# A change to a kernel

A Trainium2 kernel in Tile for eight cores. Each change is traced through the code before it is run; then its result is given, and at the end why.

## The inputs

From the reference program:

~~~python
D_MODEL = 1024
BATCH = 1
SEQ = 1024
DEPTH = 1
N_META = 16
D_CONV = D_MODEL
CONV_WIDTH = 31
N_HEADS = 8
HEAD_DIM = 128
N_KV_HEADS = 2
N_IDX_HEADS = 8
IDX_DIM = 64
TOPK_MAX = 256
D_FF = 2816
FFN_CONV_WIDTH = 3
ROPE_THETA = 10000.0
Q_BLOCK = 128
EPS = 1e-6
META_BONUS = 1e30
COLS = (
    2 * D_CONV,
    N_HEADS * HEAD_DIM,
    N_KV_HEADS * HEAD_DIM,
    N_KV_HEADS * HEAD_DIM,
    N_IDX_HEADS * IDX_DIM,
    IDX_DIM,
    N_IDX_HEADS,
    2 * D_MODEL,
)
D_IN_PROJ = sum(COLS)
kernel_name = "hybrid_conformer_dsa_gated_block"
_drawn_inputs = setup_float32
def setup_float32(seed: int = 0) -> dict:
    key = jax.random.key(0)
    ks = jax.random.split(key, 20)
    f32 = jnp.float32
    def nrm(k, shape, scale):
        return jax.random.normal(k, shape, f32) * scale
    def gain(k, shape):
        return 1.0 + 0.05 * jax.random.normal(k, shape, f32)
    return {
        "x": jax.random.normal(ks[0], (BATCH, SEQ, D_MODEL), f32),
        "meta_tokens": nrm(ks[1], (N_META, D_MODEL), 1.0),
        "mix_norm_g": gain(ks[2], (DEPTH, D_MODEL)),
        "w_in": nrm(ks[3], (DEPTH, D_MODEL, D_IN_PROJ), D_MODEL ** -0.5),
        "conv_ln_g": gain(ks[4], (DEPTH, D_CONV)),
        "conv_ln_b": nrm(ks[5], (DEPTH, D_CONV), 0.01),
        "conv_dw_w": nrm(ks[6], (DEPTH, CONV_WIDTH, D_CONV), CONV_WIDTH ** -0.5),
        "conv_dw_b": nrm(ks[7], (DEPTH, D_CONV), 0.01),
        "conv_pw_out": nrm(ks[8], (DEPTH, D_CONV, D_MODEL), D_CONV ** -0.5),
        "attn_w_o": nrm(ks[9], (DEPTH, N_HEADS * HEAD_DIM, D_MODEL), (N_HEADS * HEAD_DIM) ** -0.5),
        "w_merge_out": nrm(ks[10], (DEPTH, D_MODEL, D_MODEL), D_MODEL ** -0.5),
        "ffn_norm_g": gain(ks[11], (DEPTH, D_MODEL)),
        "ffn_up": nrm(ks[12], (DEPTH, D_MODEL, 2 * D_FF), D_MODEL ** -0.5),
        "ffn_dw_w": nrm(ks[13], (DEPTH, FFN_CONV_WIDTH, 2 * D_FF), FFN_CONV_WIDTH ** -0.5),
        "ffn_dw_b": nrm(ks[14], (DEPTH, 2 * D_FF), 0.01),
        "ffn_down": nrm(ks[15], (DEPTH, D_FF, D_MODEL), D_FF ** -0.5),
        "final_norm_g": gain(ks[16], (D_MODEL,)),
    }
def setup_float32(seed=0):
    import zlib
    import numpy as np
    out = dict(_drawn_inputs(seed))
    spreads = {}
    factors = {'conv_ln_g': 2.789, 'conv_ln_b': 8.0, 'conv_dw_b': 8.0, 'ffn_dw_b': 8.0}
    for name, (base, spread) in spreads.items():
        noise = np.random.default_rng([zlib.crc32(name.encode()), seed]).standard_normal(out[name].shape)
        drawn = base * np.exp(spread * noise) if base else spread * noise
        out[name] = __import__('jax').numpy.asarray(drawn.astype(out[name].dtype))
    for name, factor in factors.items():
        out[name] = (out[name] * factor).astype(out[name].dtype)
    return out
def setup_inputs():
    return {k: jnp.asarray(v).astype(jnp.bfloat16) for k, v in setup_float32(0).items()}
~~~

## The kernel

This version passes the check below. Parts that the changes do not touch are left out, as marked.

~~~python
import numpy as np
import ml_dtypes
from concourse import mybir
import concourse.bass as bass
AF = mybir.ActivationFunctionType
ALU = mybir.AluOpType
AX = mybir.AxisListType
F32 = mybir.dt.float32
BF = mybir.dt.bfloat16
GROUPS = [list(range(8))]
AXES = ("core_a", "core_b", "hbm")
D = 1024
S = 1024
NM = 16
DFF = 2816
EPS = 1e-6
NEG = -1e30
NB = 9
NW = 6
NE = 8
HEAT0 = 9
TOPK = 256
def input_shard_spec():
    return {
        "x": (None, AXES, None),
        "conv_dw_w": (None, None, AXES),
        "conv_dw_b": (None, AXES),
    }
def _bf(a):
    return np.ascontiguousarray(np.asarray(a, np.float32).astype(ml_dtypes.bfloat16))
# ... lines 31 to 50 left out
    cs = []
# ... lines 52 to 74 left out
    big = n > kk
# ... lines 76 to 82 left out
def kernel(tc, ins, outs):
    nc = tc.nc
    T = {k: nc.inline_tensor(v, name="tab_" + k) for k, v in _tables().items()}
    w_in = ins["w_in"][0]
    def kview(w):
        return w.rearrange("(k p) c -> p k c", p=128)
    from contextlib import ExitStack
    with ExitStack() as es:
        P = es.enter_context(tc.sbuf_pool(name="pers", bufs=1))
        W = es.enter_context(tc.sbuf_pool(name="wts", bufs=NW))
        PS = es.enter_context(tc.psum_pool(name="ps", bufs=1))
        es_e = ExitStack()
        E = es_e.enter_context(tc.sbuf_pool(name="early", bufs=1))
        L = es_e.enter_context(tc.sbuf_pool(name="late", bufs=1))
        def b1(dt=F32):
            return PS.tile([128, 512 if dt == F32 else 1024], dt, tag="b1", bufs=4, name="b1")
        def b2():
            return PS.tile([128, 1024], F32, tag="b2", bufs=2, name="b2")
        KEEP = {"mats", "ft", "dwT", "gfb", "ki_all", "kv_all", "hT_all", "ga_rx", "gb_rx", "c_rx", "hb_rx",
                "sTb", "h3", "fo", "fs", "warm", "sel", "hb_tx", "vA", "lnh", "xT", "kTm", "vm"}
        LATE = {"csq", "ls", "zc", "zT", "mb", "qT", "vb", "osb", "oT", "mix", "att", "ssq", "sT", "sg2", "rs", "lmeta",
                "qm", "ml", "m8", "mp", "mpT", "pm", "pmT"}
        def SYNC():
            return mybir.DependencyInfo(mybir.DependencyClass.Sync, mybir.DependencyReason.DATA)
        def follow(later, earlier):
            tc.add_manual_dep(later.ins, earlier.ins.name,
                              mybir.DependencyInfo(mybir.DependencyClass.NoSync, mybir.DependencyReason.DATA),
                              reason="issue order")
        def pt(shape, dt, name):
            return (P if name in KEEP else L if name in LATE else E).tile(shape, dt, name=name)
        mm = nc.tensor.matmul
        V, A, G = nc.vector, nc.scalar, nc.gpsimd
        ET = mybir.EngineType
        es_m = ExitStack()
        es_m.enter_context(tc.manual_schedule(engines={ET.PE, ET.SP, ET.Pool}))
        big = []
        def load(dst, src, lag=2, dep=None):
            i = nc.sync.dma_start(out=dst, in_=src)
            if len(big) >= lag:
                tc.add_manual_dep(i.ins, big[-lag].ins.name, SYNC(), reason="pace")
            if dep is not None:
                tc.add_manual_dep(i.ins, dep.ins.name, SYNC(), reason="order")
            big.append(i)
        def wtile(shape, pool=None, tag="w", bufs=None):
            t = (pool or W).tile([128, 4096], BF, tag=tag, name="w", **({"bufs": bufs} if bufs else {}))
            n = int(np.prod(shape[1:]))
            v = t[:, 0:n]
            if len(shape) == 3:
                return v.rearrange("p (a b) -> p a b", a=shape[1])
            return v.rearrange("p (a b c) -> p a b c", a=shape[1], b=shape[2])
        wi = kview(w_in)
        xo = pt([128, D], BF, "xo")
        xm = pt([16, D], BF, "xm")
        nc.sync.dma_start(out=xo[:], in_=ins["x"][0])
        w_qi = E.tile([128, 8, 584], BF, tag="bg", name="w_qi")
        nc.sync.dma_start(out=w_qi[:, :, 512:584], in_=wi[:, :, 4096:4168])
        for i in range(2):
            nc.sync.dma_start(out=w_qi[:, 4 * i:4 * i + 4, 0:512], in_=wi[:, 4 * i:4 * i + 4, 3584:4096])
        mats = pt([128, 6, 128], BF, "mats")
        A.dma_start(out=mats[:], in_=T["mats"][:, :, :])
        ident, rotq, roti, ones, rep = (mats[:, i, :] for i in range(5))
        delta = mats[:, 5, 0:32]
        ft = pt([128, 64], F32, "ft")
        A.dma_start(out=ft[:], in_=T["f"][:, :])
        pid_a = nc.scalar.partition_id()
        cs = pt([128, 4, 144], BF, "cs")
        A.dma_start(out=cs[:, :, 16:144], in_=T["cs"][:, :, bass.ds(pid_a * 128 + 16, 128)])
        vecA = pt([32, 128], BF, "vecA")
        vecG = pt([8, 128], BF, "vecG")
        vecB = pt([128, 2, 128], BF, "vecB")
        dummy = E.tile([128, 512], BF, tag="xs", bufs=2, name="dummy")
        V.memset(dummy[:], 0.5)
        qz = pt([128, 8, 128], BF, "qz")
        V.memset(qz[:], 0.0)
        def heat(n, w=512):
            ps = b1()
            for _ in range(n):
                mm(ps[:, 0:w], lhsT=dummy[:, 0:128], rhs=dummy[:, 0:w], start=True, stop=True)
        def rows(v):
            return v.flatten().rearrange("(r c) -> r c", c=128)
# ... lines 163 to 174 left out
        wk4 = E.tile([128, 512], BF, tag="sg", bufs=2, name="wk4")
        V.memset(wk4[0:36, :], 0.0)
        wk4 = wk4[:].rearrange("v (g p c) -> v g p c", g=4, p=4)
        brow = E.tile([128, 512], BF, tag="sa", bufs=2, name="brow")
        for p in range(4):
            nc.sync.dma_start(out=wk4[5 - p:36 - p, :, p, :],
                              in_=ins["conv_dw_w"][0].rearrange("k (g c) -> k g c", g=4))
        for p in range(4):
            nc.sync.dma_start(out=brow[0:1, :].rearrange("o (g p c) -> o g p c", g=4, p=4)[:, :, p, :],
                              in_=ins["conv_dw_b"][:, :].rearrange("o (g c) -> o g c", g=4))
        pid = nc.sync.partition_id()
        w_kv = wtile([128, 8, 512])
        w_tp = pt([128, 8, 4, 128], BF, "w_tp")
        TPC = (0, 1024, 4168, 5192)
        def load_tp(i, dep=None):
            load(w_tp[:, :, i, :], wi[:, :, bass.ds(pid * 128 + TPC[i], 128)], dep=dep)
        w_q = [wtile([128, 8, 512]) for _ in range(2)]
        ki_all = pt([128, 8, 128], BF, "ki_all")
        kv_all = pt([128, 8, 512], BF, "kv_all")
        hT_all = pt([128, 8, 8, 128], BF, "hT_all")
        ga_rx = pt([128, 8, 130], BF, "ga_rx")
        gb_rx = pt([128, 8, 130], BF, "gb_rx")
        c_rx = pt([128, 8, 130], BF, "c_rx")
        hb_rx = pt([128, 8, 2, 16], BF, "hb_rx")
        fa = hT_all[:].rearrange("p r k c -> p r (k c)")
        cc = es.enter_context(tc.collective(
            replica_groups=GROUPS,
            shared_outs=[ki_all[:], kv_all[:], hT_all[:], ga_rx[:], gb_rx[:], c_rx[:], hb_rx[:]],
            sems=9))
        incs = {}
        def send(i, dst, src, **kw):
            incs[i] = cc.remote_dma_broadcast_einops(dst, src, remote_sem=cc.sems[i], **kw)
        def recv(i, dst):
            cc.wait_inc(cc.sems[i], incs[i], acquire=[dst])
        warm = pt([128, 2], F32, "warm")
        V.memset(warm[:], 1.0)
        A.activation(warm[:, 0:1], warm[:, 1:2], AF.Abs_reciprocal_sqrt)
        vA = pt([128, 32], F32, "vA")
        hT = pt([128, 8, 144], BF, "hT")
        xT = pt([128, 8, 130], BF, "xT")
        ss = pt([128, 8], F32, "ss")
        junk = [E.tile([128, 1072], BF, tag="s2", bufs=4, name="junk")[:, 0:D] for _ in range(2)]
        hh = [E.tile([128, 1072], BF, tag="s2", bufs=4, name="hh")[:, 0:D] for _ in range(2)]
        A.activation(junk[0][:], xo[:], AF.Square, accum_out=ss[:, 0:1])
        A.activation(ss[:, 2:3], ss[:, 0:1], AF.Abs_reciprocal_sqrt, scale=1.0 / D, bias=ft[:, 28:29])
        V.tensor_scalar(hh[0][:], xo[:], ss[:, 2:3], None, ALU.mult)
        heat(HEAT0)
        tp = b1(BF)
        gmix = pt([128, 8], F32, "gmix")[:]
        nc.tensor.transpose(tp[:, 0:8], vecG[:], ident[0:8, 0:8])
        V.tensor_copy(gmix, tp[:, 0:8])
        for half in range(2):
            tp = b1(BF)
            for k in range(4):
                kk = 4 * half + k
                nc.tensor.transpose(tp[:, k * 128:k * 128 + 128], hh[0][:, kk * 128:kk * 128 + 128], ident)
            V.tensor_tensor(hT[:, 4 * half:4 * half + 4, 16:144], tp[:, 0:512].rearrange("p (k n) -> p k n", k=4),
                            gmix[:, 4 * half:4 * half + 4].unsqueeze(2).to_broadcast([128, 4, 128]), ALU.mult)
        hT_own = pt([128, 8, 128], BF, "hT_own")
        heat(2)
        def rope(ps, reps, fin):
            m = reps * 128
            xs = E.tile([128, 512], BF, tag="xs", bufs=2, name="xs")
            A.copy(xs[:, 0:m], ps)
            yield
            rp = b1()
            mm(rp[:, 0:m], lhsT=roti, rhs=xs[:, 0:m], start=True, stop=True)
            t1 = E.tile([128, 512], BF, tag="t1", bufs=2, name="t1")
            t2 = E.tile([128, 512], BF, tag="t2", bufs=2, name="t2")
            def v3(a):
                return a[:, 0:m].rearrange("p (r n) -> p r n", r=reps)
            cb = cs[:, 2, 16:144].unsqueeze(1).to_broadcast([128, reps, 128])
            sb = cs[:, 3, 16:144].unsqueeze(1).to_broadcast([128, reps, 128])
            V.tensor_tensor(v3(t1), v3(xs), cb, ALU.mult)
            V.tensor_tensor(v3(t2), v3(rp), sb, ALU.mult)
            yield fin(v3(t1), v3(t2))
        def rope_p(ps, n, w, c0, out):
            m = n * w
            xs = E.tile([128, 512], BF, tag="xs", bufs=2, name="xs")
            A.copy(xs[:, 0:m], ps)
            yield
            rp = b1()
            mm(rp[:, 0:m], lhsT=rotq, rhs=xs[:, 0:m], start=True, stop=True)
            t1 = E.tile([128, 512], BF, tag="t1", bufs=2, name="t1")
            t2 = E.tile([128, 512], BF, tag="t2", bufs=2, name="t2")
            A.copy(t2[:, 0:m], rp[:, 0:m])
            def v3(a):
                return a[:, 0:m].rearrange("p (r n) -> p r n", r=n)
            cb = cs[:, 0, c0:c0 + w].unsqueeze(1).to_broadcast([128, n, w])
            sb = cs[:, 1, c0:c0 + w].unsqueeze(1).to_broadcast([128, n, w])
            G.tensor_tensor(v3(t1), v3(xs), cb, ALU.mult)
            G.tensor_tensor(v3(t2), v3(t2), sb, ALU.mult)
            G.tensor_tensor(out, v3(t1), v3(t2), ALU.add)
            yield
        ki_own = pt([128, 128], BF, "ki_own")
        ps = b1()
        for k in range(8):
            for i in range(2):
                mm(ps[64 * i:64 * i + 64, 0:128], lhsT=w_qi[:, k, 512:576], rhs=hT[:, k, 16:144],
                   start=k == 0, stop=k == 7, skip_group_check=True)
        r_ki = rope(ps[:, 0:128], 1,
                    lambda a, b: V.tensor_tensor(ki_own[:].unsqueeze(1), a, b, ALU.add))
        next(r_ki)
        ps = b1()
        for t in range(4):
            for k in range(8):
                mm(ps[:, t * 128:t * 128 + 128], lhsT=w_qi[:, k, t * 128:t * 128 + 128], rhs=hT[:, k, 16:144],
                   start=k == 0, stop=k == 7)
            if t == 0:
                ki_done = next(r_ki)
                send(0, ki_all[:], ki_own[:], repeat="R p f -> S p R f")
                G.tensor_copy(hT_own[:], hT[:, :, 16:144])
                send(2, hT_all[:], hT_own[:], repeat="R p k f -> S p R k f")
        A.activation(junk[1][0:16, :], xm[:], AF.Square, accum_out=ss[0:16, 4:5])
        A.activation(ss[0:16, 6:7], ss[0:16, 4:5], AF.Abs_reciprocal_sqrt, scale=1.0 / D, bias=ft[0:16, 28:29])
        V.tensor_scalar(hh[1][0:16, :], xm[:], ss[0:16, 6:7], None, ALU.mult)
        def qfin(a, b):
            for i in range(2):
                V.tensor_tensor(qz[64 * i:64 * i + 64, i:8:2, :], a[64 * i:64 * i + 64], b[64 * i:64 * i + 64], ALU.add)
        r_qi = rope(ps[:], 4, qfin)
        next(r_qi)
        widx = pt([128, 8], F32, "widx")
        pw_ = b1()
        for k in range(8):
            mm(pw_[:, 0:8], lhsT=hT[:, k, 16:144], rhs=w_qi[:, k, 576:584], start=k == 0, stop=k == 7)
        tp = b1(BF)
        nc.tensor.transpose(tp[:, 0:32], vecA[:], ident[0:32, 0:32])
        next(r_qi)
        V.tensor_copy(widx[:], pw_[:, 0:8])
        V.tensor_copy(vA[:], tp[:, 0:32])
        dgw = pt([128, 8, 128], BF, "dgw")
        for h in range(8):
            V.tensor_scalar(dgw[:, h, :], ident, widx[:, h:h + 1], None, ALU.mult)
        gffn = vA[:, 8:16]
        lnh = pt([128, 16], F32, "lnh")
        V.tensor_scalar(lnh[:], vA[:, 16:32], 0.5, None, ALU.mult)
        tp = b1(BF)
        for g in range(4):
            nc.tensor.transpose(tp[:, 36 * g:36 * g + 36], wk4[0:36, g, :, :].rearrange("v p c -> v (p c)"),
                                ident[0:36, 0:36])
        w4 = pt([128, 4, 36], BF, "w4")
        V.tensor_scalar(w4[:], tp[:, 0:144].rearrange("p (g v) -> p g v", g=4), 0.5, None, ALU.mult)
        Dg = E.tile([128, 8, 584], BF, tag="bg", name="Dg")[:].rearrange("p a b -> p (a b)")[:, 0:4 * 36 * 32]
        Dg = Dg.rearrange("p (g v c) -> p g v c", g=4, v=36)
        def build_D(g):
            G.tensor_tensor(Dg[:, g], w4[:, g, :].unsqueeze(2).to_broadcast([128, 36, 32]),
                            delta.unsqueeze(1).to_broadcast([128, 36, 32]), ALU.mult)
        tp = b1(BF)
        for k in range(8):
            nc.tensor.transpose(tp[:, k * 128:k * 128 + 128], xo[:, k * 128:k * 128 + 128], ident)
        A.copy(xT[:, :, 2:130], tp[:].rearrange("p (k n) -> p k n", k=8))
        tp = b1(BF)
        for k in range(8):
            nc.tensor.transpose(tp[:, k * 16:k * 16 + 16], hh[1][0:16, k * 128:k * 128 + 128], ident[0:16, 0:16])
        V.tensor_tensor(hT[:, :, 0:16], tp[:, 0:128].rearrange("p (k n) -> p k n", k=8),
                        gmix.unsqueeze(2).to_broadcast([128, 8, 16]), ALU.mult)
        tp = b1(BF)
# ... lines 332 to 336 left out
        for i in range(2):
            nc.tensor.transpose(tp[:, 88 * i:88 * i + 88], vecB[0:88, i, :], ident[0:88, 0:88])
        A.copy(dwT[:], tp[:, 0:176])
        cm = pt([128, 1024], BF, "cm")
        nc.sync.dma_start(out=cm[:], in_=T["cm"][:, bass.ds(1024 - pid * 128, 1024)])
        rowt = pt([128, 16], F32, "rowt")
        nc.sync.dma_start(out=rowt[:], in_=T["row"][:, bass.ds(pid, 1), :].rearrange("p a b -> p (a b)"))
        vis = L.tile([128, 1024], BF, tag="pe", bufs=2, name="vis")
        load(w_kv, wi[:, :, 3072:3584], dep=ki_done)
        load_tp(1)
        load_tp(0)
        load_tp(2)
        load_tp(3)
        for i in range(2):
            load(w_q[i], wi[:, :, 2048 + 512 * i:2560 + 512 * i])
        G.tensor_scalar(vis[:], cm[:], -1.0, None, ALU.is_ge)
        build_D(0)
        recv(0, ki_all[:])
        acc = b2()
        rr = {}
        def dots(h):
            r = rr[h] = E.tile([128, 1072], BF, tag="s2", bufs=4, name="relu")[:, 0:1024]
            for i in range(2):
                dp = b1()
                mm(dp[:], lhsT=qz[:, h, :], rhs=ki_all[:, 4 * i:4 * i + 4, :], start=True, stop=True)
                if i == 0:
                    A.activation(r[:, 0:512], dp[:], AF.Relu)
                else:
                    V.tensor_scalar(r[:, 512:1024], dp[:], 0.0, None, ALU.max)
        def wsum(h):
            for i in range(2):
                mm(acc[:, 512 * i:512 * i + 512], lhsT=dgw[:, h, :], rhs=rr[h][:, 512 * i:512 * i + 512],
                   start=h == 0, stop=h == 7)
        for g in range(1, 4):
            build_D(g)
        dots(0)
        for h in range(1, 8):
            dots(h)
            wsum(h - 1)
        wsum(7)
        kv_own = pt([128, 512], BF, "kv_own")
        kTm = pt([128, 2, 16], BF, "kTm")
        kfull = pt([128, 2, 144], BF, "kfull")
        ps = b1()
        for g in range(2):
            for k in range(8):
                mm(ps[:, g * 144:g * 144 + 144], lhsT=w_kv[:, k, g * 128:g * 128 + 128], rhs=hT[:, k, :],
                   start=k == 0, stop=k == 7)
        r_k = rope_p(ps[:, 0:288], 2, 144, 0, kfull[:])
        next(r_k)
        ps2 = b1()
        for k in range(8):
            mm(ps2[:, 0:256], lhsT=hT[:, k, 16:144], rhs=w_kv[:, k, 256:512], start=k == 0, stop=k == 7)
        next(r_k)
        A.copy(kv_own[:, 256:512], ps2[:, 0:256])
        G.tensor_copy(kv_own[:, 0:256].rearrange("p (g n) -> p g n", g=2), kfull[:, :, 16:144])
        vm = pt([16, 256], BF, "vm")
        ps = b1()
        for k in range(8):
            mm(ps[0:16, 0:256], lhsT=hT[:, k, 0:16], rhs=w_kv[:, k, 256:512], start=k == 0, stop=k == 7)
        A.copy(vm[:], ps[0:16, 0:256])
        send(1, kv_all[:], kv_own[:], repeat="R p f -> S p R f")
        G.tensor_copy(kTm[:], kfull[:, :, 0:16])
        vb = pt([64, 8, 128], BF, "vb")
        vx = pt([64, 256], BF, "vx")
        ps = b1()
        mm(ps[0:64, 0:256], lhsT=rep[0:16, 0:64], rhs=vm[:], start=True, stop=True)
        A.copy(vx[:], ps[0:64, 0:256])
        recv(2, hT_all[:])
        sc = pt([128, 1024], F32, "sc")
        sz = L.tile([128, 1024], F32, tag="lm", bufs=2, name="sz")
        jk = L.tile([128, 1024], BF, tag="pT", bufs=2, name="jk")
# ... lines 409 to 411 left out
        K = float(TOPK - NM)
# ... lines 413 to 435 left out
        V.max(out=v8[:], in_=sz[:])
# ... lines 437 to 441 left out
        Xp = E.tile([128, 1072], BF, tag="s2", bufs=4, name="Xp")[:].rearrange("p (g t) -> p g t", g=4)
        G.memset(Xp[:, :, 0:8], 0.0)
        def tp_mm(i, blk):
            ps = b1()
            if blk < 2:
                for k in range(8):
                    mm(ps[:], lhsT=w_tp[:, k, i, :], rhs=hT_all[:, 4 * blk:4 * blk + 4, k, :], start=k == 0, stop=k == 7)
                return ps
            for k in range(8):
                mm(ps[:, 0:16], lhsT=w_tp[:, k, i, :], rhs=hT[:, k, 0:16], start=k == 0, stop=k == 7)
            return ps
        for blk in (2, 0, 1):
# ... lines 454 to 456 left out
            sg = E.tile([128, 512], BF, tag="sg", bufs=2, name="sg")
            A.activation(sg[:, 0:n], pg[:, 0:n], AF.Tanh, scale=0.5)
            pa = tp_mm(0, blk)
            sa = E.tile([128, 512], BF, tag="sa", bufs=2, name="sa")
            A.copy(sa[:, 0:n], pa[:, 0:n])
            A.activation(sg[:, 0:n], sg[:, 0:n], AF.Copy, bias=1.0)
            G.tensor_tensor(hc[:, c0:c0 + n], sa[:, 0:n], sg[:, 0:n], ALU.mult)
        def shift_in(g, p, eng):
            (A.copy if eng is A else eng.tensor_copy)(
                Xp[32 * p:32 * p + 32, g, 8:268],
                hc[32 * g:32 * g + 32, :].rearrange("c (t p) -> c p t", p=4)[:, p, :])
        qT = pt([128, 8, 130], BF, "qT")
        pend = None
        for (h0, n) in ((0, 3), (3, 3), (6, 2)):
            if h0 == 3:
                for g in range(4):
                    for p in range(4):
                        shift_in(g, p, G if p < 2 else A)
            ps = b1()
            for i in range(n):
                h = h0 + i
                for k in range(8):
                    mm(ps[:, 130 * i:130 * i + 130], lhsT=w_q[h // 4][:, k, (h % 4) * 128:(h % 4) * 128 + 128],
                       rhs=hT[:, k, 14:144], start=k == 0, stop=k == 7)
            if pend:
                next(pend)
            pend = rope_p(ps[:, 0:130 * n], n, 130, 14, qT[:, h0:h0 + n, :])
            next(pend)
        recv(1, kv_all[:])
        def load2(w):
            r = []
            for i in range(2):
                t = wtile([128, 8, 512])
                load(t, kview(w)[:, :, 512 * i:512 * i + 512])
                r.append(t)
            return r
        w_pw = load2(ins["conv_pw_out"][0])
        w_o = load2(ins["attn_w_o"][0])
        w_mg = load2(ins["w_merge_out"][0])
        gfb = pt([128, D], BF, "gfb")
        nc.sync.dma_start(out=gfb[:], in_=ins["final_norm_g"][:].partition_broadcast(128))
        sel = pt([128, 16], BF, "sel")
        nc.sync.dma_start(out=sel[:], in_=T["sel"][:, bass.ds(pid, 1), :].rearrange("p a b -> p (a b)"))
        next(pend)
        c_s = 128.0 ** -0.5
        lmeta = pt([128, 8, 16], F32, "lmeta")
        att = pt([128, 8, 8], F32, "att")
        mmax, mxx, nb, ssum, msum, rinv = (att[:, i, :] for i in range(6))
        oT = pt([128, 8, 130], BF, "oT")
        def special():
            ps = b1()
            for h in range(8):
                mm(ps[:, 16 * h:16 * h + 16], lhsT=qT[:, h, 2:130], rhs=kTm[:, h // 4, :], start=True, stop=True)
            A.activation(lmeta[:], ps[:, 0:128].rearrange("p (h m) -> p h m", h=8), AF.Copy, scale=-c_s)
            V.tensor_reduce(mmax, lmeta[:], AX.X, ALU.min)
            ps = b1()
            qm = pt([128, 16], BF, "qm")
            A.copy(qm[:].rearrange("p (h q) -> p h q", h=8), qT[:, :, 0:2])
            for g in range(2):
                mm(ps[0:8, 16 * g:16 * g + 16], lhsT=qm[:, 8 * g:8 * g + 8], rhs=kTm[:, g, :], start=True, stop=True)
            ml = pt([8, 2, 16], F32, "ml")
            V.tensor_tensor(ml[:], ps[0:8, 0:32].rearrange("p (g m) -> p g m", g=2),
                            ft[0:8, 32:64].rearrange("p (g m) -> p g m", g=2), ALU.add)
            m8 = pt([8, 4], F32, "m8")
            V.tensor_reduce(m8[:, 0:2], ml[:], AX.X, ALU.max)
# ... lines 522 to 539 left out
        spc = special()
        csq = L.tile([128, 8, 130], BF, tag="sq", name="csq")
        ls = pt([128, 4, 130], F32, "ls")
        lb = pt([128, 2, 130], BF, "lb")
        zc = L.tile([128, 8, 130], BF, tag="zo", name="zc")
        zT = pt([128, 8, 130], BF, "zT")
        def ln_stats():
            A.activation(csq[:], c_rx[:], AF.Square)
            st = b1()
            for k in range(8):
                mm(st[:, 0:130], lhsT=ones, rhs=c_rx[:, k, :], start=k == 0, stop=k == 7)
            for k in range(8):
                mm(st[:, 256:386], lhsT=ones, rhs=csq[:, k, :], start=k == 0, stop=k == 7)
            A.activation(ls[:, 0, :], st[:, 0:130], AF.Copy, scale=1.0 / D)
            A.activation(ls[:, 2, :], st[:, 256:386], AF.Copy, scale=1.0 / D)
            G.tensor_tensor(ls[:, 1, :], ls[:, 0, :], ls[:, 0, :], ALU.mult)
            G.tensor_tensor(ls[:, 1, :], ls[:, 2, :], ls[:, 1, :], ALU.subtract)
            G.tensor_scalar(ls[:, 1, :], ls[:, 1, :], 0.0, None, ALU.max)
            return A.activation(ls[:, 3, :], ls[:, 1, :], AF.Abs_reciprocal_sqrt, bias=ft[:, 28:29])
        def ln_apply():
            G.tensor_tensor(zc[:], c_rx[:], ls[:, 0, :].unsqueeze(1).to_broadcast([128, 8, 130]), ALU.subtract)
            G.tensor_tensor(zc[:], zc[:], ls[:, 3, :].unsqueeze(1).to_broadcast([128, 8, 130]), ALU.mult)
        def ln_affine():
            for k in range(8):
                G.tensor_scalar(zc[:, k, :], zc[:, k, :], lnh[:, k:k + 1], lnh[:, 8 + k:9 + k], ALU.mult, ALU.add)
        def ln_tanh():
            A.activation(zT[:], zc[:], AF.Tanh)
            G.tensor_tensor(zT[:], zT[:], zc[:], ALU.mult)
        def ln_sum():
            V.tensor_tensor(zT[:], zT[:], zc[:], ALU.add)
        c_tx = pt([128, 8, 130], BF, "c_tx")
        def window(src, c0, w):
            v = src[:, c0:c0 + 1]
            return bass.AP(tensor=v.tensor, offset=v.offset, ap=[list(v.ap[0]), [32, 8], [1, w]])
        def shift_out(g, r, src, eng):
            q = 3 - r
            n = 33 if q >= 2 else 32
            c0 = 3 if q >= 2 else 4
            d0 = q - 2 if q >= 2 else q + 2
            (A.copy if eng is A else eng.tensor_copy)(
                c_tx[32 * g:32 * g + 32, :, d0:d0 + 4 * n - 3:4], window(src[32 * r:32 * r + 32, :], c0, n))
        for g in range(4):
            ps = b1()
            if g == 2:
                next(spc)
            mm(ps[:, 0:260], lhsT=brow[0:1, 128 * g:128 * g + 128], rhs=ones[0:1, 0:1].to_broadcast([1, 260]),
               start=True, stop=False)
            for t in range(9):
                mm(ps[:, 0:260], lhsT=Dg[:, g, 32 - 4 * t:36 - 4 * t, :].rearrange("p v c -> p (v c)"),
# ... lines 589 to 592 left out
            else:
                cev = E.tile([128, 512], BF, tag="t1", bufs=2, name="cev")
# ... lines 595 to 602 left out
        def proj_T(w, rhs, fn, groups=((0, 3), (3, 3), (6, 2))):
            for (n0, n) in groups:
                ps = b1()
                for i in range(n):
                    c = n0 + i
                    for k in range(8):
                        mm(ps[:, 130 * i:130 * i + 130], lhsT=w[c // 4][:, k, (c % 4) * 128:(c % 4) * 128 + 128],
                           rhs=rhs[:, k, :], start=k == 0, stop=k == 7)
                fn(n0, n, ps[:, 0:130 * n].rearrange("p (r n) -> p r n", r=n))
                yield
        mix = pt([128, 8, 130], BF, "mix")
        g_tx = [pt([128, 8, 130], BF, "g_tx%d" % i) for i in range(2)]
        def gate(i, blk):
            pg = tp_mm(2 + i, blk)
            if blk < 2:
                A.activation(g_tx[i][:, 4 * blk:4 * blk + 4, 2:130],
                             pg[:].rearrange("p (r n) -> p r n", r=4), AF.Tanh, scale=0.5)
            else:
                A.activation(g_tx[i][:, :, 0:2], pg[:, 14:16].unsqueeze(1).to_broadcast([128, 8, 2]), AF.Tanh,
                             scale=0.5)
        for blk in (2, 0, 1):
            gate(0, blk)
        next(spc)
        send(3, ga_rx[:], g_tx[0][:], rearrange="R p S c -> S p R c")
        recv(4, c_rx[:])
        ln_done = ln_stats()
        osb = L.tile([128, 8, 130], BF, tag="sq", name="osb")
        O = [b1() for _ in range(2)]
        lps, pes, pTs, lms = {}, {}, {}, {}
        def logits(h):
            lp = lps[h] = b2()
            for i in range(2):
                mm(lp[:, 512 * i:512 * i + 512], lhsT=qT[:, h, 2:130],
                   rhs=kv_all[:, 4 * i:4 * i + 4, 128 * (h // 4):128 * (h // 4) + 128], start=True, stop=True)
        def ttr(h):
            lm = lms[h] = L.tile([128, 1024], F32, tag="lm", bufs=2, name="lm")
            V.tensor_tensor_reduce(lm[:], lps[h][:], mb[:], -c_s, mmax[:, h:h + 1], ALU.add, ALU.min, mxx[:, h:h + 1])
        def expo(h):
            pe = pes[h] = L.tile([128, 1024], BF, tag="pe", bufs=2, name="pe")
            A.activation(pe[:], lms[h][:], AF.Exp, bias=mxx[:, h:h + 1], scale=-1.0, accum_out=ssum[:, h:h + 1])
        def flip(h):
            tp = b1(BF)
            for k in range(8):
                nc.tensor.transpose(tp[:, 128 * k:128 * k + 128], pes[h][:, 128 * k:128 * k + 128], ident)
            pTs[h] = L.tile([128, 1024], BF, tag="pT", bufs=2, name="pT")
            (A.copy if h in (1, 4, 7) else V.tensor_copy)(pTs[h][:], tp[:])
        def av(h):
            g = h // 4
            for k in range(8):
                mm(O[g][:, 128 * (h % 4):128 * (h % 4) + 128], lhsT=pTs[h][:, 128 * k:128 * k + 128],
                   rhs=kv_all[:, k, 256 + 128 * g:384 + 128 * g],
                   start=(k == 0 and h % 4 == 0), stop=False, skip_group_check=True)
        pm = pt([128, 8, 16], BF, "pm")
        pmT = pt([64, 2, 128], BF, "pmT")
        def fin_a(g):
            h0, h1 = 4 * g, 4 * g + 4
            V.tensor_tensor(lmeta[:, h0:h1, :], lmeta[:, h0:h1, :],
                            mxx[:, h0:h1].unsqueeze(2).to_broadcast([128, 4, 16]), ALU.subtract)
            A.activation(pm[:, h0:h1, :], lmeta[:, h0:h1, :], AF.Exp, scale=-1.0)
        def fin_a2(g):
            h0, h1 = 4 * g, 4 * g + 4
            V.tensor_reduce(msum[:, h0:h1], pm[:, h0:h1, :], AX.X, ALU.add)
            V.tensor_tensor(msum[:, h0:h1], msum[:, h0:h1], ssum[:, h0:h1], ALU.add)
            V.reciprocal(rinv[:, h0:h1], msum[:, h0:h1])
        def fin_b(g):
            tp = b1(BF)
            nc.tensor.transpose(tp[0:64, 0:128], pm[:, 4 * g:4 * g + 4, :].rearrange("p h m -> p (h m)"), ident)
            V.tensor_copy(pmT[:, g, :], tp[0:64, 0:128])
        def fin_c(g):
            mm(O[g][:], lhsT=pmT[:, g, :], rhs=vb[:, 4 * g:4 * g + 4, :], start=False, stop=True, skip_group_check=True)
            V.tensor_tensor(osb[:, 4 * g:4 * g + 4, 0:128], O[g][:].rearrange("p (h d) -> p h d", h=4),
                            rinv[:, 4 * g:4 * g + 4].unsqueeze(2).to_broadcast([128, 4, 128]), ALU.mult)
        def fin_d(g):
            tp = b1(BF)
            for h in range(4):
                nc.tensor.transpose(tp[:, 128 * h:128 * h + 128], osb[:, 4 * g + h, 0:128], ident)
            V.tensor_copy(oT[:, 4 * g:4 * g + 4, 2:130], tp[:, 0:512].rearrange("p (h n) -> p h n", h=4))
        es_m.close()
        es_m.enter_context(tc.manual_schedule(engines={ET.PE, ET.SP, ET.Pool, ET.Activation, ET.DVE}))
        ln_apply()
        recv(3, ga_rx[:])
        ln_affine()
        logits(0)
        logits(1)
        gate(1, 2)
        ttr(0)
        expo(0)
        ttr(1)
        gate(1, 0)
        expo(1)
        for h in range(8):
            if h < 6:
                logits(h + 2)
                ttr(h + 2)
            if h == 1:
                gate(1, 1)
                send(8, gb_rx[:], g_tx[1][:], rearrange="R p S c -> S p R c")
            flip(h)
            if h < 6:
                expo(h + 2)
            if h:
                av(h - 1)
            if h == 0:
                next(spc)
            if h == 2:
                fin_a(0)
# ... lines 709 to 731 left out
        def mixb(n0, n, ps):
            t = L.tile([128, 3, 130], BF, tag="mb3", bufs=2, name="mb3")
            V.scalar_tensor_tensor(t[:, 0:n, :], gb_rx[:, n0:n0 + n, :], 1.0, ps, ALU.add, ALU.mult)
            V.tensor_tensor(mix[:, n0:n0 + n, :], mix[:, n0:n0 + n, :], t[:, 0:n, :], ALU.add)
# ... lines 736 to 739 left out
        ssq = L.tile([128, 8, 130], BF, tag="sq", name="ssq")
        rs = pt([128, 2, 130], F32, "rs")
        sg2 = pt([128, 8, 130], BF, "sg2")
        def resid(n0, n, ps):
            V.scalar_tensor_tensor(sT[:, n0:n0 + n, :], ps, 0.5, xT[:, n0:n0 + n, :], ALU.mult, ALU.add)
            A.activation(ssq[:, n0:n0 + n, :], sT[:, n0:n0 + n, :], AF.Square)
            G.tensor_copy(sTb[:, n0:n0 + n, :], sT[:, n0:n0 + n, :])
            V.tensor_tensor(sg2[:, n0:n0 + n, :], sT[:, n0:n0 + n, :],
                            gffn[:, n0:n0 + n].unsqueeze(2).to_broadcast([128, n, 130]), ALU.mult)
# ... lines 749 to 767 left out
        FP = es.enter_context(tc.sbuf_pool(name="ffn", bufs=1, reuse_waits="tile"))
# ... lines 769 to 772 left out
        def fslot(shape, i):
            if i < NE or i >= NE + NW:
                return wtile(shape, FP, "f%d" % i, 1)
            return wtile(shape)
# ... lines 777 to 793 left out
        hsel = K2.tile([128, 16, 16], F32, name="hsel")
        hh2 = K2.tile([128, 16], F32, name="hh2")
        F = b2()
# ... lines 797 to 801 left out
        def up_mm(u, c0, c1):
            c, j = divmod(u, 2)
            if u not in ups:
                ups[u] = b1()
            for i in range(2):
                for k in range(8):
                    mm(ups[u][:, 130 * i + c0:130 * i + c1], lhsT=wu[c][:, k, i, 128 * j:128 * j + 128],
                       rhs=h3[:, k, c0:c1], start=k == 0, stop=k == 7)
        def evac(u):
            ps = ups[u]
            y = ys[u] = [K2.tile([128, 128], F32, tag="y%d" % i, bufs=4, name="y%d" % i) for i in range(2)]
# ... lines 813 to 822 left out
        def glu(u, eng):
            y = ys[u]
            A.activation(y[0][:], y[0][:], AF.Silu)
            gg[u] = K2.tile([128, 128], BF, tag="gg", bufs=4, name="gg")
            eng.tensor_tensor(gg[u][:], y[0][:], y[1][:], ALU.mult)
        def down(u):
            c, j = divmod(u, 2)
            for i in range(2):
                mm(F[:, 512 * i:512 * i + 512], lhsT=gg[u][:], rhs=wd[c][:, j, 512 * i:512 * i + 512],
                   start=False, stop=u == 21, skip_group_check=True)
# ... lines 833 to 850 left out
        junk = K2.tile([128, D], BF, tag="junk", name="junk")
# ... lines 852 to 865 left out
~~~

## The check

Each version is built for the chip and then run in the instruction-level simulator with its race detector on. The run must end, and the outputs must be finite and agree with the reference within bounds. A version can fail by a data race, a semaphore race, a deadlock, NaN or inf, wrong values, a read of memory that it has not written, or a refusal by the build. The simulator fills memory that was never written with NaN and refuses most reads of bytes that still belong to an earlier tile. Tile gives a tile its slot at its first write; tiles of one tag take their slots in the order in which the code first writes them, while other ready work may be reordered; a deadlock over slots is found when the kernel is built. The race detector takes semaphore waits and drains, with what follows from them, as order. Queue order serves between TensorE's matmuls and transposes, except in the row-tile case below; on another engine it does not order a compute instruction's write after an earlier compute instruction's read, whatever the distance. It also counts as data races, when nothing orders them, two engines on one PSUM bank and 32-partition quadrant, reads included; two matmuls from different row tiles of one tiling mode into one bank and quadrant; and two Pool instructions in which different Q7 cores both read or both write the same 16 partitions, the cores being counted from each operand's start partition. A wait on an engine's compute instruction covers its earlier compute instructions. Most reads of SBUF or PSUM bytes last written under another tensor's name are refused, padding included.

## Change 1, to the kernel above

~~~diff
--- before.py
+++ after.py
@@ -18,7 +18,7 @@
 NB = 9
 NW = 6
 NE = 8
-HEAT0 = 9
+HEAT0 = 10
 TOPK = 256
 def input_shard_spec():
     return {
@@ -134,19 +134,22 @@
         xo = pt([128, D], BF, "xo")
         xm = pt([16, D], BF, "xm")
         nc.sync.dma_start(out=xo[:], in_=ins["x"][0])
+        warm = pt([128, 2], F32, "warm")
+        V.memset(warm[:], 1.0)
+        A.activation(warm[:, 0:1], warm[:, 1:2], AF.Abs_reciprocal_sqrt)
         w_qi = E.tile([128, 8, 584], BF, tag="bg", name="w_qi")
         nc.sync.dma_start(out=w_qi[:, :, 512:584], in_=wi[:, :, 4096:4168])
-        for i in range(2):
-            nc.sync.dma_start(out=w_qi[:, 4 * i:4 * i + 4, 0:512], in_=wi[:, 4 * i:4 * i + 4, 3584:4096])
         mats = pt([128, 6, 128], BF, "mats")
         A.dma_start(out=mats[:], in_=T["mats"][:, :, :])
         ident, rotq, roti, ones, rep = (mats[:, i, :] for i in range(5))
         delta = mats[:, 5, 0:32]
         ft = pt([128, 64], F32, "ft")
         A.dma_start(out=ft[:], in_=T["f"][:, :])
-        pid_a = nc.scalar.partition_id()
+        nc.sync.dma_start(out=w_qi[:, 0:4, 0:512], in_=wi[:, 0:4, 3584:4096])
+        nc.sync.dma_start(out=w_qi[:, 4:8, 0:512], in_=wi[:, 4:8, 3584:4096])
+        pid = nc.sync.partition_id()
         cs = pt([128, 4, 144], BF, "cs")
-        A.dma_start(out=cs[:, :, 16:144], in_=T["cs"][:, :, bass.ds(pid_a * 128 + 16, 128)])
+        nc.sync.dma_start(out=cs[:, :, 16:144], in_=T["cs"][:, :, bass.ds(pid * 128 + 16, 128)])
         vecA = pt([32, 128], BF, "vecA")
         vecG = pt([8, 128], BF, "vecG")
         vecB = pt([128, 2, 128], BF, "vecB")
@@ -182,8 +185,8 @@
         for p in range(4):
             nc.sync.dma_start(out=brow[0:1, :].rearrange("o (g p c) -> o g p c", g=4, p=4)[:, :, p, :],
                               in_=ins["conv_dw_b"][:, :].rearrange("o (g c) -> o g c", g=4))
-        pid = nc.sync.partition_id()
         w_kv = wtile([128, 8, 512])
+        load(w_kv[:, 0:4, :], wi[:, 0:4, 3072:3584])
         w_tp = pt([128, 8, 4, 128], BF, "w_tp")
         TPC = (0, 1024, 4168, 5192)
         def load_tp(i, dep=None):
@@ -206,9 +209,6 @@
             incs[i] = cc.remote_dma_broadcast_einops(dst, src, remote_sem=cc.sems[i], **kw)
         def recv(i, dst):
             cc.wait_inc(cc.sems[i], incs[i], acquire=[dst])
-        warm = pt([128, 2], F32, "warm")
-        V.memset(warm[:], 1.0)
-        A.activation(warm[:, 0:1], warm[:, 1:2], AF.Abs_reciprocal_sqrt)
         vA = pt([128, 32], F32, "vA")
         hT = pt([128, 8, 144], BF, "hT")
         xT = pt([128, 8, 130], BF, "xT")
@@ -223,6 +223,7 @@
         gmix = pt([128, 8], F32, "gmix")[:]
         nc.tensor.transpose(tp[:, 0:8], vecG[:], ident[0:8, 0:8])
         V.tensor_copy(gmix, tp[:, 0:8])
+        heat(1)
         for half in range(2):
             tp = b1(BF)
             for k in range(4):
@@ -232,15 +233,16 @@
                             gmix[:, 4 * half:4 * half + 4].unsqueeze(2).to_broadcast([128, 4, 128]), ALU.mult)
         hT_own = pt([128, 8, 128], BF, "hT_own")
         heat(2)
+        r_last = [None]
         def rope(ps, reps, fin):
             m = reps * 128
             xs = E.tile([128, 512], BF, tag="xs", bufs=2, name="xs")
-            A.copy(xs[:, 0:m], ps)
+            r_last[0] = A.copy(xs[:, 0:m], ps)
             yield
             rp = b1()
             mm(rp[:, 0:m], lhsT=roti, rhs=xs[:, 0:m], start=True, stop=True)
             t1 = E.tile([128, 512], BF, tag="t1", bufs=2, name="t1")
-            t2 = E.tile([128, 512], BF, tag="t2", bufs=2, name="t2")
+            t2 = E.tile([128, 512], BF, tag="t2", bufs=3, name="t2")
             def v3(a):
                 return a[:, 0:m].rearrange("p (r n) -> p r n", r=reps)
             cb = cs[:, 2, 16:144].unsqueeze(1).to_broadcast([128, reps, 128])
@@ -250,21 +252,20 @@
             yield fin(v3(t1), v3(t2))
         def rope_p(ps, n, w, c0, out):
             m = n * w
-            xs = E.tile([128, 512], BF, tag="xs", bufs=2, name="xs")
-            A.copy(xs[:, 0:m], ps)
+            def v3(a):
+                return a[:, 0:m].rearrange("p (r n) -> p r n", r=n)
+            A.copy(out, v3(ps))
             yield
             rp = b1()
-            mm(rp[:, 0:m], lhsT=rotq, rhs=xs[:, 0:m], start=True, stop=True)
-            t1 = E.tile([128, 512], BF, tag="t1", bufs=2, name="t1")
-            t2 = E.tile([128, 512], BF, tag="t2", bufs=2, name="t2")
+            mm(rp[:, 0:m], lhsT=rotq, rhs=out.rearrange("p r n -> p (r n)"), start=True, stop=True)
+            t2 = E.tile([128, 512], BF, tag="t2", bufs=3, name="t2")
             A.copy(t2[:, 0:m], rp[:, 0:m])
-            def v3(a):
-                return a[:, 0:m].rearrange("p (r n) -> p r n", r=n)
             cb = cs[:, 0, c0:c0 + w].unsqueeze(1).to_broadcast([128, n, w])
             sb = cs[:, 1, c0:c0 + w].unsqueeze(1).to_broadcast([128, n, w])
-            G.tensor_tensor(v3(t1), v3(xs), cb, ALU.mult)
+            yield
+            G.tensor_tensor(out, out, cb, ALU.mult)
             G.tensor_tensor(v3(t2), v3(t2), sb, ALU.mult)
-            G.tensor_tensor(out, v3(t1), v3(t2), ALU.add)
+            G.tensor_tensor(out, out, v3(t2), ALU.add)
             yield
         ki_own = pt([128, 128], BF, "ki_own")
         ps = b1()
@@ -275,31 +276,35 @@
         r_ki = rope(ps[:, 0:128], 1,
                     lambda a, b: V.tensor_tensor(ki_own[:].unsqueeze(1), a, b, ALU.add))
         next(r_ki)
-        ps = b1()
-        for t in range(4):
-            for k in range(8):
-                mm(ps[:, t * 128:t * 128 + 128], lhsT=w_qi[:, k, t * 128:t * 128 + 128], rhs=hT[:, k, 16:144],
-                   start=k == 0, stop=k == 7)
-            if t == 0:
-                ki_done = next(r_ki)
-                send(0, ki_all[:], ki_own[:], repeat="R p f -> S p R f")
-                G.tensor_copy(hT_own[:], hT[:, :, 16:144])
-                send(2, hT_all[:], hT_own[:], repeat="R p k f -> S p R k f")
-        A.activation(junk[1][0:16, :], xm[:], AF.Square, accum_out=ss[0:16, 4:5])
-        A.activation(ss[0:16, 6:7], ss[0:16, 4:5], AF.Abs_reciprocal_sqrt, scale=1.0 / D, bias=ft[0:16, 28:29])
-        V.tensor_scalar(hh[1][0:16, :], xm[:], ss[0:16, 6:7], None, ALU.mult)
-        def qfin(a, b):
-            for i in range(2):
-                V.tensor_tensor(qz[64 * i:64 * i + 64, i:8:2, :], a[64 * i:64 * i + 64], b[64 * i:64 * i + 64], ALU.add)
-        r_qi = rope(ps[:], 4, qfin)
-        next(r_qi)
+        def qfin(t0):
+            def f(a, b):
+                for i in range(2):
+                    V.tensor_tensor(qz[64 * i:64 * i + 64, 2 * t0 + i:2 * t0 + 4:2, :], a[64 * i:64 * i + 64],
+                                    b[64 * i:64 * i + 64], ALU.add)
+            return f
+        r_qi = []
+        for t0 in (0, 2):
+            ps = b1()
+            for t in range(2):
+                for k in range(8):
+                    mm(ps[:, t * 128:t * 128 + 128], lhsT=w_qi[:, k, (t0 + t) * 128:(t0 + t) * 128 + 128],
+                       rhs=hT[:, k, 16:144], start=k == 0, stop=k == 7)
+                if t0 + t == 0:
+                    ki_done = next(r_ki)
+                    send(0, ki_all[:], ki_own[:], repeat="R p f -> S p R f")
+                    G.tensor_copy(hT_own[:], hT[:, :, 16:144])
+            r = rope(ps[:, 0:256], 2, qfin(t0))
+            next(r)
+            r_qi.append(r)
+            if t0 == 2:
+                next(r_qi[0])
         widx = pt([128, 8], F32, "widx")
         pw_ = b1()
         for k in range(8):
             mm(pw_[:, 0:8], lhsT=hT[:, k, 16:144], rhs=w_qi[:, k, 576:584], start=k == 0, stop=k == 7)
         tp = b1(BF)
         nc.tensor.transpose(tp[:, 0:32], vecA[:], ident[0:32, 0:32])
-        next(r_qi)
+        next(r_qi[1])
         V.tensor_copy(widx[:], pw_[:, 0:8])
         V.tensor_copy(vA[:], tp[:, 0:32])
         dgw = pt([128, 8, 128], BF, "dgw")
@@ -319,6 +324,10 @@
         def build_D(g):
             G.tensor_tensor(Dg[:, g], w4[:, g, :].unsqueeze(2).to_broadcast([128, 36, 32]),
                             delta.unsqueeze(1).to_broadcast([128, 36, 32]), ALU.mult)
+        sq_m = A.activation(junk[1][0:16, :], xm[:], AF.Square, accum_out=ss[0:16, 4:5])
+        A.activation(ss[0:16, 6:7], ss[0:16, 4:5], AF.Abs_reciprocal_sqrt, scale=1.0 / D, bias=ft[0:16, 28:29])
+        V.tensor_scalar(hh[1][0:16, :], xm[:], ss[0:16, 6:7], None, ALU.mult)
+        follow(sq_m, r_last[0])
         tp = b1(BF)
         for k in range(8):
             nc.tensor.transpose(tp[:, k * 128:k * 128 + 128], xo[:, k * 128:k * 128 + 128], ident)
@@ -342,16 +351,19 @@
         rowt = pt([128, 16], F32, "rowt")
         nc.sync.dma_start(out=rowt[:], in_=T["row"][:, bass.ds(pid, 1), :].rearrange("p a b -> p (a b)"))
         vis = L.tile([128, 1024], BF, tag="pe", bufs=2, name="vis")
-        load(w_kv, wi[:, :, 3072:3584], dep=ki_done)
-        load_tp(1)
-        load_tp(0)
-        load_tp(2)
-        load_tp(3)
+        load(w_kv[:, 4:8, :], wi[:, 4:8, 3072:3584], dep=ki_done)
         for i in range(2):
-            load(w_q[i], wi[:, :, 2048 + 512 * i:2560 + 512 * i])
+            for k in range(2):
+                load(w_q[i][:, 4 * k:4 * k + 4, :], wi[:, 4 * k:4 * k + 4, 2048 + 512 * i:2560 + 512 * i])
+        hold = big[-2]
+        for i in (1, 0, 2, 3):
+            load_tp(i)
+        recv(0, ki_all[:])
         G.tensor_scalar(vis[:], cm[:], -1.0, None, ALU.is_ge)
         build_D(0)
-        recv(0, ki_all[:])
+        send(2, hT_all[:], hT_own[:], repeat="R p k f -> S p R k f")
+        for g in range(1, 4):
+            build_D(g)
         acc = b2()
         rr = {}
         def dots(h):
@@ -367,8 +379,6 @@
             for i in range(2):
                 mm(acc[:, 512 * i:512 * i + 512], lhsT=dgw[:, h, :], rhs=rr[h][:, 512 * i:512 * i + 512],
                    start=h == 0, stop=h == 7)
-        for g in range(1, 4):
-            build_D(g)
         dots(0)
         for h in range(1, 8):
             dots(h)
@@ -389,19 +399,36 @@
             mm(ps2[:, 0:256], lhsT=hT[:, k, 16:144], rhs=w_kv[:, k, 256:512], start=k == 0, stop=k == 7)
         next(r_k)
         A.copy(kv_own[:, 256:512], ps2[:, 0:256])
-        G.tensor_copy(kv_own[:, 0:256].rearrange("p (g n) -> p g n", g=2), kfull[:, :, 16:144])
+        next(r_k)
         vm = pt([16, 256], BF, "vm")
         ps = b1()
         for k in range(8):
             mm(ps[0:16, 0:256], lhsT=hT[:, k, 0:16], rhs=w_kv[:, k, 256:512], start=k == 0, stop=k == 7)
         A.copy(vm[:], ps[0:16, 0:256])
+        G.tensor_copy(kv_own[:, 0:256].rearrange("p (g n) -> p g n", g=2), kfull[:, :, 16:144])
         send(1, kv_all[:], kv_own[:], repeat="R p f -> S p R f")
         G.tensor_copy(kTm[:], kfull[:, :, 0:16])
+        qT = pt([128, 8, 130], BF, "qT")
+        pend = []
+        for (h0, n) in ((0, 3), (3, 3), (6, 2)):
+            ps = b1()
+            for i in range(n):
+                h = h0 + i
+                for k in range(8):
+                    mm(ps[:, 130 * i:130 * i + 130], lhsT=w_q[h // 4][:, k, (h % 4) * 128:(h % 4) * 128 + 128],
+                       rhs=hT[:, k, 14:144], start=k == 0, stop=k == 7)
+            if pend:
+                next(pend[-1])
+            pend.append(rope_p(ps[:, 0:130 * n], n, 130, 14, qT[:, h0:h0 + n, :]))
+            next(pend[-1])
         vb = pt([64, 8, 128], BF, "vb")
         vx = pt([64, 256], BF, "vx")
         ps = b1()
         mm(ps[0:64, 0:256], lhsT=rep[0:16, 0:64], rhs=vm[:], start=True, stop=True)
         A.copy(vx[:], ps[0:64, 0:256])
+        next(pend[2])
+        next(pend[0])
+        next(pend[1])
         recv(2, hT_all[:])
         sc = pt([128, 1024], F32, "sc")
         sz = L.tile([128, 1024], F32, tag="lm", bufs=2, name="sz")
@@ -461,27 +488,15 @@
             A.copy(sa[:, 0:n], pa[:, 0:n])
             A.activation(sg[:, 0:n], sg[:, 0:n], AF.Copy, bias=1.0)
             G.tensor_tensor(hc[:, c0:c0 + n], sa[:, 0:n], sg[:, 0:n], ALU.mult)
+            if blk == 0:
+                next(pend[2])
         def shift_in(g, p, eng):
             (A.copy if eng is A else eng.tensor_copy)(
                 Xp[32 * p:32 * p + 32, g, 8:268],
                 hc[32 * g:32 * g + 32, :].rearrange("c (t p) -> c p t", p=4)[:, p, :])
-        qT = pt([128, 8, 130], BF, "qT")
-        pend = None
-        for (h0, n) in ((0, 3), (3, 3), (6, 2)):
-            if h0 == 3:
-                for g in range(4):
-                    for p in range(4):
-                        shift_in(g, p, G if p < 2 else A)
-            ps = b1()
-            for i in range(n):
-                h = h0 + i
-                for k in range(8):
-                    mm(ps[:, 130 * i:130 * i + 130], lhsT=w_q[h // 4][:, k, (h % 4) * 128:(h % 4) * 128 + 128],
-                       rhs=hT[:, k, 14:144], start=k == 0, stop=k == 7)
-            if pend:
-                next(pend)
-            pend = rope_p(ps[:, 0:130 * n], n, 130, 14, qT[:, h0:h0 + n, :])
-            next(pend)
+        for g in range(4):
+            for p in range(4):
+                shift_in(g, p, G if p < 2 else A)
         recv(1, kv_all[:])
         def load2(w):
             r = []
@@ -497,7 +512,6 @@
         nc.sync.dma_start(out=gfb[:], in_=ins["final_norm_g"][:].partition_broadcast(128))
         sel = pt([128, 16], BF, "sel")
         nc.sync.dma_start(out=sel[:], in_=T["sel"][:, bass.ds(pid, 1), :].rearrange("p a b -> p (a b)"))
-        next(pend)
         c_s = 128.0 ** -0.5
         lmeta = pt([128, 8, 16], F32, "lmeta")
         att = pt([128, 8, 8], F32, "att")
@@ -509,6 +523,7 @@
                 mm(ps[:, 16 * h:16 * h + 16], lhsT=qT[:, h, 2:130], rhs=kTm[:, h // 4, :], start=True, stop=True)
             A.activation(lmeta[:], ps[:, 0:128].rearrange("p (h m) -> p h m", h=8), AF.Copy, scale=-c_s)
             V.tensor_reduce(mmax, lmeta[:], AX.X, ALU.min)
+            yield
             ps = b1()
             qm = pt([128, 16], BF, "qm")
             A.copy(qm[:].rearrange("p (h q) -> p h q", h=8), qT[:, :, 0:2])
@@ -578,10 +593,20 @@
             d0 = q - 2 if q >= 2 else q + 2
             (A.copy if eng is A else eng.tensor_copy)(
                 c_tx[32 * g:32 * g + 32, :, d0:d0 + 4 * n - 3:4], window(src[32 * r:32 * r + 32, :], c0, n))
+        g_tx = [pt([128, 8, 130], BF, "g_tx%d" % i) for i in range(2)]
+        def gate(i, blk):
+            pg = tp_mm(2 + i, blk)
+            if blk < 2:
+                A.activation(g_tx[i][:, 4 * blk:4 * blk + 4, 2:130],
+                             pg[:].rearrange("p (r n) -> p r n", r=4), AF.Tanh, scale=0.5)
+            else:
+                A.activation(g_tx[i][:, :, 0:2], pg[:, 14:16].unsqueeze(1).to_broadcast([128, 8, 2]), AF.Tanh,
+                             scale=0.5)
+        for blk in (2, 0, 1):
+            gate(0, blk)
+        send(3, ga_rx[:], g_tx[0][:], rearrange="R p S c -> S p R c")
         for g in range(4):
             ps = b1()
-            if g == 2:
-                next(spc)
             mm(ps[:, 0:260], lhsT=brow[0:1, 128 * g:128 * g + 128], rhs=ones[0:1, 0:1].to_broadcast([1, 260]),
                start=True, stop=False)
             for t in range(9):
@@ -611,21 +636,7 @@
                 fn(n0, n, ps[:, 0:130 * n].rearrange("p (r n) -> p r n", r=n))
                 yield
         mix = pt([128, 8, 130], BF, "mix")
-        g_tx = [pt([128, 8, 130], BF, "g_tx%d" % i) for i in range(2)]
-        def gate(i, blk):
-            pg = tp_mm(2 + i, blk)
-            if blk < 2:
-                A.activation(g_tx[i][:, 4 * blk:4 * blk + 4, 2:130],
-                             pg[:].rearrange("p (r n) -> p r n", r=4), AF.Tanh, scale=0.5)
-            else:
-                A.activation(g_tx[i][:, :, 0:2], pg[:, 14:16].unsqueeze(1).to_broadcast([128, 8, 2]), AF.Tanh,
-                             scale=0.5)
-        for blk in (2, 0, 1):
-            gate(0, blk)
         next(spc)
-        send(3, ga_rx[:], g_tx[0][:], rearrange="R p S c -> S p R c")
-        recv(4, c_rx[:])
-        ln_done = ln_stats()
         osb = L.tile([128, 8, 130], BF, tag="sq", name="osb")
         O = [b1() for _ in range(2)]
         lps, pes, pTs, lms = {}, {}, {}, {}
@@ -679,17 +690,20 @@
             V.tensor_copy(oT[:, 4 * g:4 * g + 4, 2:130], tp[:, 0:512].rearrange("p (h n) -> p h n", h=4))
         es_m.close()
         es_m.enter_context(tc.manual_schedule(engines={ET.PE, ET.SP, ET.Pool, ET.Activation, ET.DVE}))
-        ln_apply()
         recv(3, ga_rx[:])
-        ln_affine()
+        recv(4, c_rx[:])
         logits(0)
         logits(1)
         gate(1, 2)
         ttr(0)
+        next(spc)
         expo(0)
         ttr(1)
         gate(1, 0)
+        ln_done = ln_stats()
         expo(1)
+        ln_apply()
+        ln_affine()
         for h in range(8):
             if h < 6:
                 logits(h + 2)
~~~

### Trace

1. The diff, hunk by hunk.
 - `HEAT0` becomes 10, and a `heat(1)` is added.
 - `warm` (pool P), its memset and its activation move up. The `w_qi` loads are reordered. `cs` is loaded from SP with `pid`, and `pid_a` goes.
 - `w_kv` loads in two halves, the first one early.
 - `rope` records `r_last`. Tag `t2` gets bufs=3.
 - `rope_p` works in place on `out`, without `xs` or `t1`, and has three yields.
 - The index queries split into two `rope` calls of 2 tiles. The `xm` norm moves down behind `follow`.
 - `w_q` loads before `w_tp`; `recv(0)`, `send(2)` and `build_D` move.
 - The `qT` matmuls now run before `recv(2)`, with `pend` a list.
 - `special` gets a `yield` after `mmax`.
 - `gate(0)` and `send(3)` move before the conv loop. `next(spc)` at `g == 2` goes.
 - `recv(4)`, `ln_stats` and `ln_apply` move into the second schedule. A `next(spc)` is added after `ttr(0)`.

2. `warm` is memset by VectorE and then read by ScalarE with no `ft` operand, so it needs nothing loaded. `cs` is written by an SP DMA under the same name, and `pid` is defined on SP just above it. Later SP uses of `pid` follow that definition. `heat(1)` takes one b1 slot that nothing reads. These close.

3. Does the half load of `w_kv` leave bytes unwritten? `w_kv[:, 0:4, :]` and `w_kv[:, 4:8, :]` cover all 8 k. `w_q[i]` gets `4 * k:4 * k + 4` for k=0,1, again all 8. `load_tp` runs for 1, 0, 2, 3. The `ki_done` dependency sits on the second `w_kv` half. `ki_done` needs `w_qi`, `hT` and `cs`, all issued on SP before it, so SP does not wait on itself. `hold` has no printed reader.

4. The qz split. For t0=0, i=0 the slice `2 * t0 + i:2 * t0 + 4:2` is 0,2; for i=1 it is 1,3. For t0=2 it is 4,6 and 5,7. Each is [64, 2, 128], matching `a` with reps=2. All 8 heads are written once in their half, and the other half keeps the memset zero. Each `rope` has two yields; `r_qi[0]` and `r_qi[1]` each get two nexts. Complete.

5. Could `xs` block? Its two slots first hold `dummy` and the ki copy. `next(r)` for t0=2 writes a third `xs` before `next(r_qi[0])` reads the second one. ScalarE is not in the first manual schedule. The TensorE rotation of the first pair needs only the earlier copy, so even with one free slot the later copy can wait for it. No cycle.

6. `t2` with three slots. `r_k` gets three nexts and finishes before `pend` starts. `pend[0]` reaches its `t2` write in trip 2 and `pend[1]` in trip 3; `next(pend[2])` writes the third `t2`. Three are live in three slots. Then `next(pend[0])` and `next(pend[1])` consume two, and `blk == 0` consumes the last. Each `pend` gets exactly three nexts, so `qT` is final before `special` reads it.

7. `rope_p` in place. `A.copy(out, v3(ps))` writes `out`; the matmul reads `out.rearrange("p r n -> p (r n)")`, a contiguous run of 288, 390 or 260 bf16. The Pool multiply then overwrites `out`. Tile tracks the overwrite against the matmul read and orders it with a semaphore. Pool operands are `out`, `cs` and `t2`, all SBUF; the Trainium skill's PSUM page says GpSimd cannot access PSUM, and `rp` is evacuated by `A.copy(t2...)` first. All three operands start at partition 0, so each core keeps its own partitions.

8. The `xm` norm. `junk[1]` and `hh[1]` (tag `s2`, 4 slots) are now written later, but still before the `hT[:, :, 0:16]` transposes and before the first `relu` tile. `follow` links two ScalarE instructions, the earlier one traced first. Closed.

9. Collectives. `send(0)` precedes `recv(0)`, and `send(2)` precedes `recv(2)`, on every core. `send(3)` needs `g_tx[0]`, filled by three `gate(0, blk)` calls after `recv(2)`. `recv(4)` stands before `ln_stats`, the first printed reader of `c_rx`. The line sending index 4 is left out, but `recv(4)` moves only later. Each index uses its own semaphore.

10. Tag `sq`: `csq` is first written in `ln_stats`, still before `osb` in `fin_c`. The `O` tiles are first written by `av(0)` and `av(4)`, after `st` is evacuated, so a slot is available to `st`. `ls` is written before `ln_apply` in program order. Closed.

11. How many pieces of `special` run? It is a generator advanced only by the printed `next(spc)` calls. Before: one at `g == 2`, one before `send(3)`, one at `h == 0`, so three. A bare `next` must reach a yield, so the old body had at least three yields, all in the left-out part, since its printed part had none. After: one before `osb`, one after `ttr(0)`, one at `h == 0`. That is three again, while the body has one more yield.

12. Tracing the new trips. The first next runs `lmeta` and `mmax` and stops at the new yield. The second runs `qm`, `ml`, `m8` and on to what was the old first yield. The third stops at the old second yield. The piece formerly run at `h == 0`, between the old second and third yields, is not reached. Could a left-out `next(spc)` restore it? The diff changes none there, so any such call counts equally before and after; the total stays one behind the yields, and the last formerly executed piece is lost.

13. What does that piece write? Its lines are left out. The printed lines give the consumer: `oT` is [128, 8, 130], and `fin_d` writes only `oT[:, 4 * g:4 * g + 4, 2:130]`. Columns 0:2 have no printed writer. `special` alone computes the attention of the two halo queries, from `qT[:, :, 0:2]`, and `oT` is declared immediately before it. `proj_T` multiplies `rhs[:, k, :]` over all 130 columns. If the lost piece is the final copy into `oT[:, :, 0:2]`, the output projection reads 8 x 2 bf16 per partition that nothing wrote.

14. Weighing. Slots, shapes, semaphores and operand rules close. `mmax` is still ready before `ttr(0)`. The one open fault is the unmatched yield, which holds on every schedule because it is decided while the program is built. Its likeliest first sign is a read of unwritten `oT` columns; NaN would follow from the same bytes. The remaining doubt is that the final piece of `special` is not printed and might hold nothing needed. The forecast is a read of memory never written.

Verdict before the run: it reads memory that it has not written, or goes out of bounds (chance of passing: 15 in 100).

### Result

The version read memory that it had not written, or went out of bounds.

~~~text
concourse.bass_interp.WorkerFailure: Worker process crashed during simulation: 1 (exit code 1), 2 (exit code 1), 3 (exit code 1), 4 (exit code 1), 5 (exit code 1), 6 (exit code 1), 7 (exit code 1), 8 (exit code 1)
Worker 1 raised RuntimeError: Attempt to read data for sbuf tensor oT_779 (id: 105) accessed memory that's partially uninitialized
(The other workers' errors are in this exception's `raised`, and on stderr.)
~~~

## Trying a fix

Steps 11 to 13 found it: `oT_779` (id 105), partially uninitialized on worker 1, is their `oT`, likely columns 0:2, after the added `yield`. The repair supplies a fourth `next(spc)` before the head loop, so `h == 0` and anything later resume `special` where they did before.

~~~diff
--- before.py
+++ after.py
@@ -703,4 +703,5 @@
         ln_done = ln_stats()
         expo(1)
+        next(spc)
         ln_apply()
         ln_affine()
~~~

Four printed advances now meet the old three yields plus the new one, so the lost piece runs at `h == 0` again, before any projection reads `oT`. The extra piece stands after `ttr(1)` and after `ln_stats`, whose b1 tile is evacuated, and before `av(0)` takes a slot of `O`. The left-out body might still hold a tile across a yield, and later phases, which the first error hid, could show a second fault. Chance of passing: 85 in 100.

The patched version passed the check.

The patched version passes, which confirms that one more advance restores the writes that `oT` lacked. The pass does not show which piece fills columns 0:2, a guess at left-out lines, and it was not run on a chip. The patch cures the fault by emitting the missing instructions and keeps the new `yield`. One piece now runs just before `ln_apply()`, not inside the head loop. Deleting the added `yield` would also mend the count, but would give up the split.

## Why change 1 failed

The deciding rule is Python's: a generator emits only the code that its `next` calls reach, so a stop added ahead of needed work needs an added call. It comes from the code. The message is a case of the other rule, that most reads of unwritten bytes are refused.

Before the change, the calls at `g == 2`, before `send(3, ...)` and at `if h == 0:`, with any in the left-out lines, ran through every piece that the output needed, with the first piece undivided. The reader is likely the output projection through `proj_T`; that call is not printed.

A chip would likely be harmed too: the program lacks those writes, so the projection would take whatever SBUF held there (not run).

The trace in hindsight. The forecast was right, by the real cause. Steps 11 to 13 decided it, and the recount of calls agrees. Step 11 goes beyond the print in "advanced only by the printed `next(spc)` calls": left-out lines may hold more, as step 12 allows, and the loss of one advance does not depend on it. Step 13 rested on left-out lines in placing the `oT[:, :, 0:2]` write in the lost piece. The message naming `oT` and the pass of the patched version settle that the emission was short by one advance and that the lost work was needed, which answers step 14's doubt.

Step 3 is false in "`w_qi`, `hT` and `cs`, all issued on SP": `hT` is written by `V.tensor_tensor(hT[:, 4 * half:4 * half + 4, 16:144], ...)` on VectorE, and the `ident` it depends on comes from `mats`, loaded by `A.dma_start`. The step's conclusion stands, since none of those waits on the held load.

Step 1 is false in saying that `ln_apply` moves into the second schedule: before the change, `ln_apply()` already stood after the second `es_m.enter_context(...)`, and it only moves later there, behind `expo(1)`. Of the three that it names, only `recv(4)` and `ln_stats` cross over, and the forecast does not rest on this.

To carry over. When a change adds a `yield` to a generator that emits kernel instructions, or moves its `next` calls, count the calls against the yields. Then check that every slice of the buffers it fills, such as `oT[:, :, 0:2]` beside `fin_d`'s `2:130`, still has a writer.
